# A change to a kernel

A Trainium2 kernel in Tile for eight cores. Each change is traced through the code before it is run; then its result is given, and at the end why.

## The inputs

From the reference program:

~~~python
D_MODEL = 1024
BATCH = 1
SEQ = 1024
DEPTH = 2
CHUNK = 64
Q_BLOCK = 128
A_WIDTH = D_MODEL // 2
CONV_WIDTH = 31
B_WIDTH = D_MODEL // 2
LRU_BLOCKS = 8
LRU_BLOCK_DIM = B_WIDTH // LRU_BLOCKS
LRU_CONV_WIDTH = 4
LRU_C = 8.0
IN_WIDTH = 2 * A_WIDTH + 2 * B_WIDTH
DIFF_HEADS = D_MODEL // 128
DIFF_HEAD_DIM = 64
DIFF_V_DIM = 2 * DIFF_HEAD_DIM
QK_WIDTH = DIFF_HEADS * 2 * DIFF_HEAD_DIM
V_WIDTH = DIFF_HEADS * DIFF_V_DIM
ROPE_THETA = 10000.0
D_FF = ((8 * D_MODEL // 3 + 255) // 256) * 256
LN_EPS = 1e-5
DN_ALPHA = (2 * DEPTH) ** 0.25
DN_BETA = (8 * DEPTH) ** -0.25
N_EVEN = (DEPTH + 1) // 2
N_ODD = DEPTH // 2
NEG_INF = -1e30
kernel_name = 'hybrid_conv_lru_diffattn_streaming_encoder'
~~~

The reference program's inputs, by name, type and shape, before any split over the cores:

~~~text
x: bfloat16 [1, 1024, 1024]
even_w_in: bfloat16 [1, 1024, 2048]
even_b_in: bfloat16 [1, 2048]
even_conv_w: bfloat16 [1, 31, 512]
even_conv_b: bfloat16 [1, 512]
even_cnorm_g: bfloat16 [1, 512]
even_cnorm_b: bfloat16 [1, 512]
even_lru_conv_w: bfloat16 [1, 4, 512]
even_lru_conv_b: bfloat16 [1, 512]
even_w_a: bfloat16 [1, 8, 64, 64]
even_b_a: bfloat16 [1, 512]
even_w_x: bfloat16 [1, 8, 64, 64]
even_b_x: bfloat16 [1, 512]
even_lru_lambda: bfloat16 [1, 512]
even_w_out: bfloat16 [1, 1024, 1024]
odd_w_qkv: bfloat16 [1, 1024, 3072]
odd_lambda_q1: bfloat16 [1, 64]
odd_lambda_k1: bfloat16 [1, 64]
odd_lambda_q2: bfloat16 [1, 64]
odd_lambda_k2: bfloat16 [1, 64]
odd_subln_g: bfloat16 [1, 128]
odd_w_out: bfloat16 [1, 1024, 1024]
mix_ln_g: bfloat16 [2, 1024]
mix_ln_b: bfloat16 [2, 1024]
ffn_w_gate: bfloat16 [2, 1024, 2816]
ffn_w_up: bfloat16 [2, 1024, 2816]
ffn_w_down: bfloat16 [2, 2816, 1024]
ffn_ln_g: bfloat16 [2, 1024]
ffn_ln_b: bfloat16 [2, 1024]
~~~

## The kernel

This version passes the check below. Lines that stand in the diff are not repeated here, as marked.

~~~python
import contextlib
import math
import ml_dtypes
import numpy as np
import concourse.bass as bass
from concourse import mybir
from concourse.kernels.custom_comms.mesh import tile_mesh_allgather_device, tile_mesh_alltoall_device
from concourse.libnrt import (
    TRN2_NUM_CORES_PER_NODE,
    PhysicalAddress,
    get_dma_mask_from_physical,
    logical_to_physical_core_id,
)
AF = mybir.ActivationFunctionType
OP = mybir.AluOpType
AX = mybir.AxisListType
BF = mybir.dt.bfloat16
F32 = mybir.dt.float32
NODE = TRN2_NUM_CORES_PER_NODE
GROUPS = [list(range(8))]
ALL = ("core_a", "core_b", "hbm")
ALPHA = 4.0**0.25
EPS = 1e-5
LAMBDA_INIT = 0.8 - 0.6 * math.exp(-0.3)
NEG = -30000.0
def input_shard_spec():
    return {
        "even_conv_w": (None, None, ALL),
        "even_conv_b": (None, ALL),
        "even_lru_conv_w": (None, None, ALL),
        "even_lru_conv_b": (None, ALL),
        "even_w_a": (None, ALL, None, None),
        "even_b_a": (None, ALL),
        "even_w_x": (None, ALL, None, None),
        "even_b_x": (None, ALL),
        "even_lru_lambda": (None, ALL),
        "ffn_w_gate": (None, None, "hbm"),
        "ffn_w_up": (None, None, "hbm"),
        "ffn_w_down": (None, "hbm", None),
    }
def pair_send(tc, cc, sem, dst, src):
    counts = set()
    for arm in tc.SwitchCoreId([mybir.EngineType.Pool], n=4 * NODE):
        lg = arm.logical % NODE
        pd = logical_to_physical_core_id(lg ^ 1, arm.node_id_4 & 1, trn_type="TRN2")
        pa = PhysicalAddress.from_phys(pd)
        mask = get_dma_mask_from_physical(arm.pa.phys, pd)
        cc.remote_dma_fused(
            [
                bass.RemoteDMATransfer(
                    dma_engine_mask=mask,
                    srcs=[src],
                    dsts=[bass.Dst(dst, rid=arm.pa.rid, pnc=pa.pnc, write_sem=sem.sem)],
                    alu_op=bass.HOSTGEN_ALU_COPY,
                )
            ]
        )
# ... lines 58 to 63 stand in the diff
    ang = np.concatenate([ang, ang, ang, ang], axis=-1).T
    return np.cos(ang).astype(ml_dtypes.bfloat16), np.sin(ang).astype(ml_dtypes.bfloat16)
def const_mats():
    ident = np.eye(128, dtype=np.float32)
    rot = np.zeros((128, 128), np.float32)
    for m in range(2):
        for d in range(32):
            rot[m * 64 + d + 32, m * 64 + d] = -1.0
            rot[m * 64 + d, m * 64 + d + 32] = 1.0
    ones = np.full((128, 128), 1.0 / 512, np.float32)
    maskl = np.zeros((128, 128), np.float32)
    maskr = np.zeros((128, 64), np.float32)
    augk = np.zeros((128, 2, 128), np.float32)
    maug = np.zeros((128, 128), np.float32)
    for m in range(2):
        maskl[m * 64, 0:64] = 1.0
        maskr[m * 64, :] = NEG
        augk[m * 64, :, :] = 1.0
# ... lines 82 to 93 stand in the diff
    sin_d = nc.inline_tensor(sin_np, name="sin_c")
    with contextlib.ExitStack() as es:
        const = es.enter_context(tc.sbuf_pool(name="const", bufs=1))
        wpool = es.enter_context(tc.sbuf_pool(name="wpool", bufs=1))
        big = es.enter_context(tc.sbuf_pool(name="big", bufs=1))
        wk = es.enter_context(tc.sbuf_pool(name="wk", bufs=2))
        ps = es.enter_context(tc.psum_pool(name="ps", bufs=8))
        m0 = tc.sbuf_pool(name="m0", bufs=1)
# ... lines 102 to 115 stand in the diff
        win_src = ins["even_w_in"][0].rearrange("(k p) (s c) -> p k s c", p=128, s=4)
        nc.sync.dma_start(out=xs[0][:], in_=xsrc[:, 0, :, :])
        for s in (1, 0, 3, 2):
            nc.sync.dma_start(out=win[:, :, s, :], in_=win_src[:, :, s, bass.ds(pid * 64, 64)])
        for j in range(1, 4):
# ... lines 121 to 140 stand in the diff
        bdi = mp.tile([128, 128], BF, name="bdi")
        nc.vector.memset(bdr[:], 0.0)
        nc.vector.memset(bdi[:], 0.0)
        for h in range(2):
# ... lines 145 to 150 stand in the diff
        for i, nm in enumerate(["mix_ln_g", "mix_ln_b", "ffn_ln_g", "ffn_ln_b"]):
            nc.sync.dma_start(out=stage2[i * 16 : i * 16 + 16, :], in_=ins[nm][:, :].rearrange("l (k c) -> (l k) c", c=128))
        cgb16 = const.tile([128, 2, 4], BF, name="cgb16")
        nc.sync.dma_start(out=cgb16[:, 0, :], in_=ins["even_cnorm_g"][0].rearrange("(q j) -> q j", j=4))
        nc.sync.dma_start(out=cgb16[:, 1, :], in_=ins["even_cnorm_b"][0].rearrange("(q j) -> q j", j=4))
        wout0 = wpool.tile([128, 2, 4, 1024], BF, name="wout0", tag="wout")
        for s in range(2):
            nc.sync.dma_start(
                out=wout0[:, 1 - s], in_=ins["even_w_out"][0, 512 * (1 - s) : 512 * (2 - s), :].rearrange("(q j) n -> q j n", j=4)
            )
        def load_ffn(l):
# ... lines 162 to 180 stand in the diff
            nc.sync.dma_start(out=wqkv[:, :, s, :], in_=qkv_src[:, :, s, bass.ds(pid * 128, 128)])
        cosT = const.tile([128, 1024], BF, name="cosT")
        sinT = const.tile([128, 1024], BF, name="sinT")
        nc.sync.dma_start(out=cosT[:], in_=cos_d[:, :])
        nc.sync.dma_start(out=sinT[:], in_=sin_d[:, :])
        lv = const.tile([128, 4, 64], BF, name="lv")
        for i, nm in enumerate(["odd_lambda_q1", "odd_lambda_k1", "odd_lambda_q2", "odd_lambda_k2"]):
            nc.sync.dma_start(out=lv[:, i, :], in_=ins[nm][:, :].to_broadcast([128, 64]))
        subg16 = const.tile([128, 1], BF, name="subg16")
# ... lines 190 to 307 stand in the diff
        nc.vector.tensor_copy(lng[:], pt2[:, 0:64])
        cgb = const.tile([128, 2, 4], F32, name="cgb")
        nc.vector.tensor_copy(cgb[:], cgb16[:])
        pm = bank("pm")
        for j in range(4):
            nc.tensor.matmul(pm[:, 0:128], ones, catY[:, j, :], start=(j == 0), stop=(j == 3))
        dY = mp.tile([128, 4, 128], BF, name="dY")
        nc.vector.tensor_tensor(dY[:], catY[:], pm[:, 0:128].unsqueeze(1).to_broadcast([128, 4, 128]), OP.subtract)
        sq = mp.tile([128, 4, 128], BF, name="sq")
        nc.scalar.activation(sq[:], dY[:], AF.Square)
        pv = bank("pv")
        for j in range(4):
            nc.tensor.matmul(pv[:, 0:128], ones, sq[:, j, :], start=(j == 0), stop=(j == 3))
        rsd = mp.tile([128, 128], F32, name="rsd")
        nc.scalar.activation(rsd[:], pv[:, 0:128], AF.Sqrt, bias=epsT[:])
        nc.vector.reciprocal(rsd[:], rsd[:])
        nc.vector.tensor_tensor(dY[:], dY[:], rsd[:].unsqueeze(1).to_broadcast([128, 4, 128]), OP.mult)
# ... lines 325 to 338 stand in the diff
            for h in range(2):
                nc.vector.bn_stats(st_[:, h, :], o[h][:])
            mv = wk.tile([128, 2], F32, name="lnmv")
            nc.vector.bn_aggr(mv[:], st_[:].rearrange("p a b -> p (a b)"))
            ve = wk.tile([128, 1], F32, name="lnve")
            nc.vector.tensor_scalar(ve[:], mv[:, 1:2], EPS, None, OP.add)
            rs = wk.tile([128, 2], F32, name="lnrs")
            nc.gpsimd.tensor_tensor(rs[:, 0:1], ve[:], nhalf[:, 0:1], OP.pow)
            nc.vector.scalar_tensor_tensor(rs[:, 1:2], mv[:, 0:1], -1.0, rs[:, 0:1], OP.mult, OP.mult)
            return mv[:, 0:1], rs[:, 0:1], rs[:, 1:2]
        def layer_norm(o):
            mu, rs, nm = ln_stats(o)
            xh = wk.tile([128, 1024], BF, name="lnxh")
            nc.vector.tensor_scalar(xh[:, 0:512], o[0][:], mu, rs, OP.subtract, OP.mult)
            nc.scalar.activation(xh[:, 512:1024], o[1][:], AF.Identity, bias=nm, scale=rs)
            return xh
        def transpose_rows(xh, nm, l, dst):
            gi = (0 if nm == "mix_ln" else 32) + l * 8
            for q in range(2):
                tpb = bank("tpx", (128, 4, 128), BF)
                for k in range(4 * q, 4 * q + 4):
                    nc.tensor.transpose(tpb[:, k % 4, :], xh[:, k * 128 : k * 128 + 128], ident)
                for k in range(4 * q, 4 * q + 4):
                    g = lng[:, gi + k : gi + k + 1]
                    b = lng[:, gi + 16 + k : gi + 17 + k]
                    if k % 2:
# ... lines 365 to 377 stand in the diff
            recv = big.tile([128, 1024], BF, name="recv")
            send = big.tile([128, 1024], BF, name="send")
            hT = big.tile([128, 11, 2, 128], BF, name="hT")
# ... lines 381 to 387 stand in the diff
                for i, ww in enumerate((wg, wu)):
                    for k in range(8):
                        nc.tensor.matmul(
                            pgs[m][:, i, 0], ww[k][:, m * 128 : m * 128 + 128], xT2[:, 0, k, :], start=(k == 0), stop=(k == 7)
                        )
            for m in range(11):
                if m < early:
                    pg = pgs[m]
                    for i, ww in enumerate((wg, wu)):
                        for k in range(8):
                            nc.tensor.matmul(
                                pg[:, i, 1], ww[k][:, m * 128 : m * 128 + 128], xT2[:, 1, k, :], start=(k == 0), stop=(k == 7)
                            )
                else:
                    pg = bank("pg", (128, 2, 2, 128))
                    for i, ww in enumerate((wg, wu)):
                        for k in range(8):
                            nc.tensor.matmul(pg[:, i], ww[k][:, m * 128 : m * 128 + 128], xT2[:, :, k, :], start=(k == 0), stop=(k == 7))
                sl = wk.tile([128, 2, 128], F32, name="sl")
                nc.scalar.activation(sl[:], pg[:, 0], AF.Silu)
                nc.vector.tensor_tensor(hT[:, m], sl[:], pg[:, 1], OP.mult)
            po = proj_out([(hT[:, m, 1, :], wd[m]) for m in range(11)], "pp")
            nc.scalar.copy(send[:, 0:512], po[0][:])
            nc.vector.tensor_copy(send[:, 512:1024], po[1][:])
# ... lines 412 to 422 stand in the diff
        xh = layer_norm(o0)
# ... lines 424 to 431 stand in the diff
                cc.remote_dma_broadcast_einops(
                    xall[j][:], x2T[:, 2 * j : 2 * j + 2, :].rearrange("p a b -> p (a b)"), remote_sem=cc.sems[j], repeat="R p f -> S p R f"
                )
                for j in range(4)
            ]
            for j in range(4):
                cc.wait_inc(cc.sems[j], incs[j], acquire=[xall[j][:]])
        lamt = const.tile([128, 2, 64], F32, name="lamt")
        lams = const.tile([128, 4], F32, name="lams")
        nc.vector.tensor_tensor(lamt[:, 0, :], lv[:, 0, :], lv[:, 1, :], OP.mult)
        nc.vector.tensor_tensor(lamt[:, 1, :], lv[:, 2, :], lv[:, 3, :], OP.mult)
        nc.vector.reduce_sum(lams[:, 0:2], lamt[:], axis=AX.X)
        nc.scalar.activation(lams[:, 2:4], lams[:, 0:2], AF.Exp)
        nlam = const.tile([128, 1], F32, name="nlam")
        nc.vector.tensor_tensor(nlam[:], lams[:, 3:4], lams[:, 2:3], OP.subtract)
        nc.vector.tensor_scalar(nlam[:], nlam[:], -LAMBDA_INIT, None, OP.add)
        subg = const.tile([128, 1], F32, name="subg")
        nc.vector.tensor_scalar(subg[:], subg16[:], 1.0 - LAMBDA_INIT, None, OP.mult)
        at = tc.sbuf_pool(name="at", bufs=1, reuse_waits="tile")
        ap = at.__enter__()
        pq = [bank(f"pq{h}") for h in range(2)]
        pk = [bank(f"pk{h}") for h in range(2)]
        pvv = [bank(f"pv{h}", (128, 4, 128)) for h in range(2)]
        for k in range(8):
            xk = xall[k // 2][:, :, (k % 2) * 128 : (k % 2) * 128 + 128]
            for dst, s in ((pq, 0), (pk, 1)):
                for h in range(2):
                    nc.tensor.matmul(dst[h][:], wqkv[:, k, s, :], xk[:, 4 * h : 4 * h + 4, :], start=(k == 0), stop=(k == 7))
            for t in range(8):
                nc.tensor.matmul(
                    pvv[t // 4][:, t % 4, :],
                    xk[:, t, :],
                    wqkv[:, k, 2, :],
                    start=(k == 0 and t % 4 == 0),
                    stop=(k == 7),
                    skip_group_check=True,
                )
        v1 = ap.tile([128, 8, 132], BF, name="v1")
        nc.vector.memset(v1[:, :, 128:129], 1.0)
        for h in range(2):
            nc.scalar.copy(v1[:, 4 * h : 4 * h + 4, 0:128], pvv[h][:])
        qT = ap.tile([128, 1024], BF, name="qT")
        kT = ap.tile([128, 1024], BF, name="kT")
        for src, dst, scale in ((pk, kT, 1.0), (pq, qT, 0.125)):
            for h in range(2):
                c = slice(h * 512, h * 512 + 512)
                raw = ap.tile([128, 512], BF, name="rraw", bufs=2)
                nc.scalar.activation(raw[:], src[h][:], AF.Identity, scale=scale)
                prot = bank("prot")
                nc.tensor.matmul(prot[:], rotm, raw[:], start=True, stop=True)
                t1 = ap.tile([128, 512], BF, name="rt1", bufs=2)
                nc.gpsimd.tensor_tensor(t1[:], raw[:], cosT[:, c], OP.mult)
                t2 = ap.tile([128, 512], BF, name="rt2", bufs=2)
                nc.vector.tensor_tensor(t2[:], prot[:], sinT[:, c], OP.mult)
                nc.vector.tensor_tensor(dst[:, c], t1[:], t2[:], OP.add)
        oT = ap.tile([128, 8, 128], BF, name="oT")
        augs, PTs = {}, {}
        def scores_max(qb):
            n = (qb + 1) * 128
            qc = slice(qb * 128, qb * 128 + 128)
            maug = ap.tile([128, 128], BF, name="maug", bufs=3)
            nc.gpsimd.tensor_copy(maug[:], cmat[:, 832:960])
            nmx = ap.tile([128, 2, 2], F32, name="nmx", bufs=3)
            npc = (n + 511) // 512
            for c0 in range(npc):
                w = min(512, n - c0 * 512)
                last = c0 == npc - 1
                scs = [bank("sc") for m in range(2)]
                for m in range(2):
                    r = slice(m * 64, m * 64 + 64)
                    nc.tensor.matmul(scs[m][:, 0:w], qT[r, qc], kT[r, c0 * 512 : c0 * 512 + w], start=True, stop=not last, skip_group_check=True)
                for m in range(2):
                    r = slice(m * 64, m * 64 + 64)
                    if last:
                        nc.tensor.matmul(scs[m][:, w - 64 : w], maskl[r, :], maskr[r, :], start=False, stop=True, skip_group_check=True)
                for m in range(2):
                    nc.vector.reduce_max(nmx[:, m, c0 : c0 + 1], scs[m][:, 0:w], axis=AX.X, negate=True)
            mview = maug[:].rearrange("p (m c) -> p m c", m=2)[:, :, 0:1]
            if npc == 1:
                nc.vector.tensor_copy(mview, nmx[:, :, 0:1])
            else:
                nc.vector.tensor_tensor(mview, nmx[:, :, 0:1], nmx[:, :, 1:2], OP.min)
            pa = bank("pa", (128, 128), BF)
            nc.tensor.transpose(pa[:], maug[:], ident)
            augs[qb] = ap.tile([128, 128], BF, name="aug", bufs=3)
            nc.vector.tensor_copy(augs[qb][:], pa[:])
        def probs(qb):
            qc = slice(qb * 128, qb * 128 + 128)
            aug = augs.pop(qb)
            PT = PTs[qb] = ap.tile([128, 2, 8, 128], BF, name="PT", bufs=3)
            for g in range(0, qb + 1, 4):
                gn = min(4, qb + 1 - g)
                st2 = [bank(f"st{m}", (128, 4, 128)) for m in range(2)]
                for i in range(gn):
                    kb = g + i
                    for m in range(2):
                        r = slice(m * 64, m * 64 + 64)
                        nc.tensor.matmul(st2[m][:, i, :], kT[r, kb * 128 : kb * 128 + 128], qT[r, qc], start=True, stop=False)
                    for m in range(2):
                        r = slice(m * 64, m * 64 + 64)
                        nc.tensor.matmul(st2[m][:, i, :], augk[1 if kb == qb else 0][r, :], aug[r, :], start=False, stop=True)
                for m in range(2):
                    nc.scalar.activation(PT[:, m, g : g + gn, :], st2[m][:, 0:gn, :], AF.Exp)
        def values(qb):
            PT = PTs.pop(qb)
            po = bank("poa", (128, 2, 129))
            for m in range(2):
                for kb in range(qb + 1):
                    nc.tensor.matmul(po[:, m, :], PT[:, m, kb, :], v1[:, kb, 0:129], start=(kb == 0), stop=(kb == qb))
            rl = ap.tile([128, 2], F32, name="rl", bufs=2)
            nc.vector.reciprocal(rl[:].unsqueeze(2), po[:, :, 128:129])
            nc.vector.tensor_scalar(rl[:, 1:2], rl[:, 1:2], nlam[:], None, OP.mult)
            o1 = ap.tile([128, 128], F32, name="o1", bufs=2)
            nc.scalar.activation(o1[:], po[:, 0, 0:128], AF.Identity, scale=rl[:, 0:1])
            od = ap.tile([128, 128], F32, name="od", bufs=2)
            nc.vector.scalar_tensor_tensor(od[:], po[:, 1, 0:128], rl[:, 1:2], o1[:], OP.mult, OP.add)
            ss = ap.tile([128, 1], F32, name="ss", bufs=2)
            nc.scalar.activation(o1[:], od[:], AF.Square, accum_out=ss[:])
            nc.gpsimd.tensor_scalar(ss[:], ss[:], 1.0 / 128, EPS, OP.mult, OP.add)
            nc.gpsimd.tensor_tensor(ss[:], ss[:], nhalf[:, 0:1], OP.pow)
            on = ons[qb] = ap.tile([128, 128], BF, name="on", bufs=3)
            nc.vector.tensor_scalar(on[:], od[:], ss[:], None, OP.mult)
        def values_t(qb):
            pot = bank("pot", (128, 128), BF)
            nc.tensor.transpose(pot[:], ons.pop(qb)[:], ident)
            nc.vector.tensor_scalar(oT[:, qb, :], pot[:], subg[:], None, OP.mult)
        ons = {}
        seq = [3, 7, 6, 5, 4, 2, 1, 0]
        stages = [scores_max, probs, values, values_t]
        lag = [0, 2, 3, 4]
        for i in range(len(seq) + lag[-1]):
            for f, d in zip(stages, lag):
                if 0 <= i - d < len(seq):
# ... lines 565 to 577 stand in the diff
            src = of[j // 2][:, (j % 2) * 256 : (j % 2) * 256 + 256]
            if j % 2:
# ... lines 580 to 592 stand in the diff
~~~

## The check

Each version is built for the chip and then run in the instruction-level simulator with its race detector on. The run must end, and the outputs must be finite and agree with the reference within bounds. A version can fail by a data race, a semaphore race, a deadlock, NaN or inf, wrong values, a read of memory that it has not written, or a refusal by the build. The simulator fills memory that was never written with NaN and refuses most reads of bytes that still belong to an earlier tile. Tile gives a tile its slot at its first write; tiles of one tag take their slots in the order in which the code first writes them, while other ready work may be reordered; a deadlock over slots is found when the kernel is built. The race detector takes semaphore waits and drains, with what follows from them, as order. Queue order serves between TensorE's matmuls and transposes, except in the row-tile case below; on another engine it does not order a compute instruction's write after an earlier compute instruction's read, whatever the distance. It also counts as data races, when nothing orders them, two engines on one PSUM bank and 32-partition quadrant, reads included; two matmuls from different row tiles of one tiling mode into one bank and quadrant; and two Pool instructions in which different Q7 cores both read or both write the same 16 partitions, the cores being counted from each operand's start partition. A wait on an engine's compute instruction covers its earlier compute instructions. Most reads of SBUF or PSUM bytes last written under another tensor's name are refused, padding included.

## Change 1, to the kernel above

~~~diff
--- before.py
+++ after.py
@@ -58,6 +58,34 @@
         counts.add(bin(mask).count("1"))
     (n,) = counts
     cc.wait_inc(sem, n, acquire=[dst])
+def send_first(tc, cc, dsts, srcs):
+    n = 0
+    for arm in tc.SwitchCoreId([mybir.EngineType.Pool], n=4 * NODE):
+        lg = arm.logical % NODE
+        r = lg % 8
+        if r == 0:
+            cc.wait_entry_barrier(synchronizes=[])
+            for j, dst in enumerate(dsts):
+                n = 0
+                for q in range(1, 8):
+                    ps = logical_to_physical_core_id(lg + q, arm.node_id_4 & 1, trn_type="TRN2")
+                    n += bin(get_dma_mask_from_physical(ps, arm.pa.phys)).count("1")
+                cc.wait_inc(cc.sems[j], n, acquire=[dst])
+            continue
+        pd = logical_to_physical_core_id(lg - r, arm.node_id_4 & 1, trn_type="TRN2")
+        pa = PhysicalAddress.from_phys(pd)
+        mask = get_dma_mask_from_physical(arm.pa.phys, pd)
+        for j, dst in enumerate(dsts):
+            cc.remote_dma_fused(
+                [
+                    bass.RemoteDMATransfer(
+                        dma_engine_mask=mask,
+                        srcs=[srcs[j]],
+                        dsts=[bass.Dst(dst[:, r, :], rid=arm.pa.rid, pnc=pa.pnc, write_sem=cc.sems[j].sem)],
+                        alu_op=bass.HOSTGEN_ALU_COPY,
+                    )
+                ]
+            )
 def rope_tables():
     inv = 10000.0 ** (-np.arange(0, 64, 2, dtype=np.float32) / 64)
     ang = np.arange(1024, dtype=np.float32)[:, None] * inv[None, :].astype(np.float32)
@@ -82,12 +110,13 @@
         augk[m * 64 + 1, 1, 64:128] = 1.0
         maug[0:64, m * 64 + 1] = NEG
     istack = np.concatenate([np.eye(64), np.eye(64)], axis=0).astype(np.float32)
-    parts = [ident, rot, ones, maskl, maskr, augk.reshape(128, 256), maug, istack]
+    parts = [ident, rot, ones, maskl, maskr, augk.reshape(128, 256), maug, istack, ALPHA * ident]
     return np.concatenate(parts, axis=1).astype(ml_dtypes.bfloat16)
 def kernel(tc, ins, outs):
     nc = tc.nc
     out = outs[0]
     pid = nc.sync.partition_id()
+    pidg = nc.gpsimd.partition_id()
     cmat_d = nc.inline_tensor(const_mats(), name="cmat_c")
     cos_np, sin_np = rope_tables()
     cos_d = nc.inline_tensor(cos_np, name="cos_c")
@@ -102,14 +131,15 @@
         mp = m0.__enter__()
         def bank(name, shape=(128, 512), dt=F32):
             return ps.tile(list(shape), dt, tag="bank", name=name)
-        cmat = const.tile([128, 1024], BF, name="cmat")
-        nc.scalar.dma_start(out=cmat[:], in_=cmat_d[:, :])
+        cmat = const.tile([128, 1152], BF, name="cmat")
+        nc.scalar.dma_start(out=cmat[:, 0:128], in_=cmat_d[:, 0:128])
         ident = cmat[:, 0:128]
         rotm = cmat[:, 128:256]
         ones = cmat[:, 256:384]
         maskl = cmat[:, 384:512]
         maskr = cmat[:, 512:576]
         augk = [cmat[:, 576:704], cmat[:, 704:832]]
+        alphai = cmat[:, 1024:1152]
         xsrc = ins["x"][0].rearrange("(t p) (j c) -> p j t c", p=128, c=256)
         xs = [big.tile([128, 8, 256], BF, name=f"xs{j}") for j in range(4)]
         win = mp.tile([128, 8, 4, 64], BF, name="win")
@@ -121,20 +151,22 @@
             nc.sync.dma_start(out=xs[j][:], in_=xsrc[:, j, :, :])
         stage = mp.tile([48, 128], BF, name="stage")
         nc.vector.memset(stage[:], 0.0)
-        nc.scalar.dma_start(out=stage[0:31, 0:64], in_=ins["even_conv_w"][0])
-        nc.scalar.dma_start(out=stage[0:30, 64:128], in_=ins["even_conv_w"][0, 1:31, :])
+        nc.scalar.dma_start(out=stage[1:32, 0:64], in_=ins["even_conv_w"][0])
+        nc.scalar.dma_start(out=stage[0:31, 64:128], in_=ins["even_conv_w"][0])
         bin_src = ins["even_b_in"][0].rearrange("(s c) -> s c", s=4)
-        nc.sync.dma_start(
-            out=stage[35:39, :].rearrange("s (h c) -> s h c", h=2),
-            in_=bin_src[:, bass.ds(pid * 64, 64)].unsqueeze(1).to_broadcast([4, 2, 64]),
+        nc.gpsimd.dma_start(
+            out=stage[36:40, :].rearrange("s (h c) -> s h c", h=2),
+            in_=bin_src[:, bass.ds(pidg * 64, 64)].unsqueeze(1).to_broadcast([4, 2, 64]),
         )
+        binr = mp.tile([1, 2, 64], BF, name="binr")
+        nc.gpsimd.dma_start(out=binr[:], in_=bin_src[0:2, bass.ds(pidg * 64, 64)].unsqueeze(0))
         nc.scalar.dma_start(
-            out=stage[31:35, :].rearrange("s (h c) -> s h c", h=2),
+            out=stage[32:36, :].rearrange("s (h c) -> s h c", h=2),
             in_=ins["even_lru_conv_w"][0].unsqueeze(1).to_broadcast([4, 2, 64]),
         )
         for i, nm in enumerate(["even_conv_b", "even_lru_conv_b", "even_b_a", "even_b_x", "even_lru_lambda"]):
             (nc.gpsimd if i % 2 else nc.scalar).dma_start(
-                out=stage[39 + i : 40 + i, :].rearrange("s (h c) -> s h c", h=2),
+                out=stage[40 + i : 41 + i, :].rearrange("s (h c) -> s h c", h=2),
                 in_=ins[nm][:, :].unsqueeze(1).to_broadcast([1, 2, 64]),
             )
         bdr = mp.tile([128, 128], BF, name="bdr")
@@ -145,6 +177,7 @@
             c = slice(h * 64, h * 64 + 64)
             nc.gpsimd.dma_start(out=bdr[c, c], in_=ins["even_w_a"][0, 0])
             nc.scalar.dma_start(out=bdi[c, c], in_=ins["even_w_x"][0, 0])
+        nc.sync.dma_start(out=cmat[:, 128:1152], in_=cmat_d[:, 128:1152])
         xown = mp.tile([128, 1024], BF, name="xown")
         nc.sync.dma_start(out=xown[:], in_=ins["x"][0, bass.ds(pid * 128, 128), :])
         stage2 = const.tile([64, 128], BF, name="stage2")
@@ -162,19 +195,148 @@
             wg = [wpool.tile([128, 1408], BF, name=f"wg{k}") for k in range(8)]
             wu = [wpool.tile([128, 1408], BF, name=f"wu{k}") for k in range(8)]
             wd = [wpool.tile([128, 1024], BF, name=f"wd{k}") for k in range(11)]
-            for k in range(8):
-                nc.sync.dma_start(out=wg[k][:], in_=ins["ffn_w_gate"][l, k * 128 : k * 128 + 128, :])
-                nc.sync.dma_start(out=wu[k][:], in_=ins["ffn_w_up"][l, k * 128 : k * 128 + 128, :])
-            for k in range(11):
-                nc.sync.dma_start(out=wd[k][:], in_=ins["ffn_w_down"][l, k * 128 : k * 128 + 128, :])
-            return wg, wu, wd
-        ffn0 = load_ffn(0)
+            def part(lo, hi):
+                for k in range(lo, min(hi, 8)):
+                    nc.sync.dma_start(out=wg[k][:], in_=ins["ffn_w_gate"][l, k * 128 : k * 128 + 128, :])
+                    nc.sync.dma_start(out=wu[k][:], in_=ins["ffn_w_up"][l, k * 128 : k * 128 + 128, :])
+                for k in range(max(lo - 8, 0), hi - 8):
+                    nc.sync.dma_start(out=wd[k][:], in_=ins["ffn_w_down"][l, k * 128 : k * 128 + 128, :])
+            return (wg, wu, wd), part
+        ffn0, ffn0_part = load_ffn(0)
+        ffn0_part(0, 5)
+        nhalf = const.tile([128, 8], F32, name="nhalf")
+        nc.vector.memset(nhalf[:], -0.5)
+        epsT = const.tile([128, 1], F32, name="epsT")
+        nc.vector.memset(epsT[:], EPS)
+        acc = [[bank(f"acc{p}{h}") for h in range(2)] for p in range(2)]
+        chv = mp.tile([128, 48], F32, name="chv")
+        hv = mp.tile([128, 48], F32, name="hv")
+        diag = mp.tile([128, 4, 128], BF, name="diag")
+        taps = mp.tile([128, 16, 2, 64], BF, name="taps")
+        sp = mp.tile([128, 2], F32, name="sp")
+        istack = cmat[:, 960:1024]
+        onesr = mp.tile([1, 512], BF, name="onesr")
+        nc.vector.memset(onesr[:], 1.0)
+        for k in range(8):
+            tp = bank("tp", (128, 8, 128), BF)
+            for t in range(8):
+                nc.tensor.transpose(tp[:, t, :], xs[k // 2][:, t, (k % 2) * 128 : (k % 2) * 128 + 128], ident)
+            xt = mp.tile([128, 8, 128], BF, name="xt", tag="xt", bufs=3)
+            nc.vector.tensor_copy(xt[:, 0:4, :], tp[:, 0:4, :])
+            nc.scalar.copy(xt[:, 4:8, :], tp[:, 4:8, :])
+            for p in range(2):
+                for h in range(2):
+                    nc.tensor.matmul(
+                        acc[p][h][:], win[:, k, 2 * p : 2 * p + 2, :], xt[:, 4 * h : 4 * h + 4, :], start=(k == 0), stop=(k == 7 and p == 1)
+                    )
+                if k == 7 and p == 0:
+                    for h in range(2):
+                        nc.tensor.matmul(acc[0][h][:], binr[:], onesr[:], start=False, stop=True)
+            if k == 1:
+                pt = bank("pst", (128, 128), BF)
+                nc.tensor.transpose(pt[:, 0:48], stage[:], ident[0:48, 0:48])
+                nc.vector.tensor_copy(chv[:], pt[:, 0:48])
+                nc.vector.tensor_scalar(hv[:], chv[:], 0.5, None, OP.mult)
+                nc.scalar.activation(sp[:, 0:1], chv[:, 44:45], AF.Softplus, scale=-1.0)
+                nc.vector.tensor_scalar(sp[:, 1:2], sp[:, 0:1], -4.0, None, OP.mult)
+                nc.vector.tensor_scalar(sp[:, 0:1], sp[:, 0:1], 4.0, None, OP.mult)
+                tapc = hv[:, 0:32].rearrange("p (e r) -> p e r", r=2)
+                for r, eng in ((0, nc.gpsimd), (1, nc.vector)):
+                    eng.tensor_tensor(
+                        taps[:, :, r, :],
+                        istack.unsqueeze(1).to_broadcast([128, 16, 64]),
+                        tapc[:, :, 1 - r : 2 - r].to_broadcast([128, 16, 64]),
+                        OP.mult,
+                    )
+                for i in range(4):
+                    nc.vector.tensor_scalar(diag[:, i, :], ident, chv[:, 32 + i : 33 + i], None, OP.mult)
+        BBG, BR, CB, LCB = [chv[:, 38 + i : 39 + i] for i in range(4)]
+        BA2, BX2 = hv[:, 42:43], hv[:, 43:44]
+        A = mp.tile([128, 528], BF, name="A")
+        nc.vector.memset(A[:, 0:15], 0.0)
+        rp = mp.tile([128, 515], BF, name="rp")
+        nc.vector.memset(rp[0:64, 0:3], 0.0)
+        tg = mp.tile([64, 2, 256, 2], F32, name="tg")
+        z = mp.tile([128, 512], F32, name="z")
+        z2 = mp.tile([128, 512], F32, name="z2")
+        for h in range(2):
+            nc.scalar.activation(tg[:, h].rearrange("c u p -> c (u p)"), acc[0][h][64:128, :], AF.Tanh, scale=0.5)
+            for p in range(2):
+                av_ = acc[0][h][0:64, :].rearrange("c (u p) -> c u p", p=2)
+                nc.vector.scalar_tensor_tensor(
+                    A[p * 64 : p * 64 + 64, 15 + 256 * h : 271 + 256 * h], tg[:, h, :, p], 1.0, av_[:, :, p], OP.add, OP.mult
+                )
+        for h in range(2):
+            hp = slice(h * 64, h * 64 + 64)
+            nc.scalar.activation(rp[hp, 3:515], acc[1][h][64:128, :], AF.Identity, bias=BR[64:128])
+        nc.gpsimd.tensor_copy(rp[64:128, 0:3], rp[0:64, 512:515])
+        for h in range(2):
+            hp = slice(h * 64, h * 64 + 64)
+            nc.scalar.activation(z[hp, :], acc[1][h][0:64, :], AF.Identity, bias=BBG[0:64])
+        pxc = bank("pxc")
+        for k in range(4):
+            nc.tensor.matmul(pxc[:], diag[:, k, :], rp[:, k : k + 512], start=(k == 0), stop=(k == 3))
+        xb = mp.tile([128, 512], BF, name="xb")
+        nc.vector.tensor_scalar(xb[:], pxc[:], LCB, None, OP.add)
+        py = bank("py")
+        pr = bank("pr")
+        pi = bank("pi")
+        def conv(lo, hi):
+            for e in range(lo, hi):
+                nc.tensor.matmul(py[:], taps[:, e], A[:, e : e + 512], start=(e == 0), stop=(e == 15))
+        conv(0, 4)
+        nc.tensor.matmul(pr[:], bdr[:], xb[:], start=True, stop=True)
+        nc.tensor.matmul(pi[:], bdi[:], xb[:], start=True, stop=True)
+        conv(4, 16)
+        rg = mp.tile([128, 512], F32, name="rg")
+        ig = mp.tile([128, 512], F32, name="ig")
+        th = mp.tile([128, 512], F32, name="th")
+        av = mp.tile([128, 512], F32, name="av")
+        st = mp.tile([128, 512], F32, name="st")
+        nc.scalar.activation(rg[:], pr[:], AF.Tanh, bias=BA2, scale=0.5)
+        nc.scalar.activation(av[:], rg[:], AF.Exp, bias=sp[:, 1:2], scale=sp[:, 1:2])
+        nc.scalar.activation(th[:], rg[:], AF.Tanh, bias=sp[:, 0:1], scale=sp[:, 0:1])
+        nc.scalar.activation(ig[:], pi[:], AF.Tanh, bias=BX2, scale=0.5)
+        nc.vector.tensor_tensor(st[:], av[:], av[:], OP.mult)
+        nc.vector.scalar_tensor_tensor(st[:], st[:], 1.0, th[:], OP.add, OP.mult)
+        C0 = math.sqrt(2.0 / math.pi)
+        nc.gpsimd.tensor_tensor(z2[:], z[:], z[:], OP.mult)
+        nc.gpsimd.tensor_scalar(z2[:], z2[:], 0.044715 * C0, C0, OP.mult, OP.add)
+        nc.gpsimd.tensor_tensor(z2[:], z2[:], z[:], OP.mult)
+        nc.scalar.activation(z2[:], z2[:], AF.Tanh)
+        nc.scalar.activation(st[:], st[:], AF.Sqrt)
+        nc.gpsimd.tensor_scalar(z2[:], z2[:], 1.0, None, OP.add)
+        gz = z2
+        nc.gpsimd.tensor_tensor(gz[:], z2[:], z[:], OP.mult)
+        cp = mp.tile([128, 512], F32, name="cp", tag="th")
+        zero = mp.tile([128, 512], F32, name="zero", tag="rg")
+        nc.gpsimd.memset(zero[64:128, :], 0.0)
+        nc.vector.tensor_tensor_scan(cp[64:128, :], av[64:128, :], zero[64:128, :], 1.0, OP.mult, OP.add)
+        nc.vector.scalar_tensor_tensor(ig[:], ig[:], 1.0, xb[:], OP.add, OP.mult)
+        nc.vector.tensor_tensor(ig[:], ig[:], st[:], OP.mult)
+        yaT = mp.tile([64, 512, 2], BF, name="yaT")
+        nc.scalar.activation(yaT[:, :, 0], py[0:64, :], AF.Identity, bias=CB[0:64])
+        nc.vector.tensor_scalar(yaT[:, :, 1], py[64:128, :], CB[64:128], None, OP.add)
+        hs = mp.tile([128, 512], F32, name="hs")
+        hini = mp.tile([128, 1], F32, name="hini")
+        ybT = mp.tile([64, 1024], BF, name="ybT")
+        nc.vector.tensor_tensor_scan(hs[:], av[:], ig[:], 0.0, OP.mult, OP.add)
+        nc.vector.tensor_copy(hini[64:128, :], hs[0:64, 511:512])
+        nc.vector.scalar_tensor_tensor(hs[64:128, :], cp[64:128, :], hini[64:128, :], hs[64:128, :], OP.mult, OP.add)
+        for h in range(2):
+            hp = slice(h * 64, h * 64 + 64)
+            nc.vector.scalar_tensor_tensor(ybT[:, h * 512 : h * 512 + 512], hs[hp, :], 0.25, gz[hp, :], OP.mult, OP.mult)
+        catB = big.tile([128, 4, 128], BF, name="catB")
+        catY = big.tile([128, 4, 128], BF, name="catY")
+        A2A = "R (p j) (S f) -> S (R p) j f"
+        tile_mesh_alltoall_device(tc, catY[:], yaT[:].rearrange("c u p -> c (u p)"), A2A, {"p": 16, "j": 4}, replica_groups=GROUPS)
+        tile_mesh_alltoall_device(tc, catB[:], ybT[:], A2A, {"p": 16, "j": 4}, replica_groups=GROUPS)
+        nc.gpsimd.tensor_copy(ffn0[0][5][0:1, 0:1], catB[0:1, 0, 0:1])
+        ffn0_part(5, 19)
         gb = {}
-        for nm in ["mix_ln_g", "mix_ln_b", "ffn_ln_g", "ffn_ln_b"]:
-            for l in range(2):
-                t = const.tile([128, 1024], BF, name=f"{nm}{l}", tag=nm)
-                nc.sync.dma_start(out=t[:], in_=ins[nm][l : l + 1, :].to_broadcast([128, 1024]))
-                gb[nm, l] = t
+        for nm in ["ffn_ln_g", "ffn_ln_b"]:
+            t = gb[nm] = const.tile([128, 1024], BF, name=f"{nm}1")
+            nc.sync.dma_start(out=t[:], in_=ins[nm][1:2, :].to_broadcast([128, 1024]))
         wqkv = wpool.tile([128, 8, 3, 128], BF, name="wqkv")
         qkv_src = ins["odd_w_qkv"][0].rearrange("(k p) (s c) -> p k s c", p=128, s=3)
         for s in range(3):
@@ -190,118 +352,6 @@
         nc.sync.dma_start(out=subg16[:], in_=ins["odd_subln_g"][0].rearrange("(p o) -> p o", o=1))
         wout1 = wpool.tile([128, 8, 1024], BF, name="wout1", tag="wout")
         nc.sync.dma_start(out=wout1[:], in_=ins["odd_w_out"][0].rearrange("(k p) n -> p k n", p=128))
-        nhalf = const.tile([128, 8], F32, name="nhalf")
-        nc.vector.memset(nhalf[:], -0.5)
-        epsT = const.tile([128, 1], F32, name="epsT")
-        nc.vector.memset(epsT[:], EPS)
-        acc = [bank(f"acc{s}") for s in range(4)]
-        order = [1, 0, 3, 2]
-        chv = mp.tile([128, 48], F32, name="chv")
-        diag = mp.tile([128, 4, 128], BF, name="diag")
-        diag2 = mp.tile([128, 16, 64], BF, name="diag2")
-        sp4 = mp.tile([128, 1], F32, name="sp4")
-        istack = cmat[:, 960:1024]
-        for k in range(8):
-            tp = bank("tp", (128, 8, 128), BF)
-            for t in range(8):
-                nc.tensor.transpose(tp[:, t, :], xs[k // 2][:, t, (k % 2) * 128 : (k % 2) * 128 + 128], ident)
-            xt = mp.tile([128, 8, 128], BF, name="xt", tag="xt", bufs=3)
-            nc.vector.tensor_copy(xt[:, 0:4, :], tp[:, 0:4, :])
-            nc.scalar.copy(xt[:, 4:8, :], tp[:, 4:8, :])
-            for s in order:
-                for h in range(2):
-                    nc.tensor.matmul(
-                        acc[s][h * 64 : h * 64 + 64, :], win[:, k, s, :], xt[:, 4 * h : 4 * h + 4, :], start=(k == 0), stop=(k == 7)
-                    )
-            if k == 4:
-                pt = bank("pst", (128, 128), BF)
-                nc.tensor.transpose(pt[:, 0:48], stage[:], ident[0:48, 0:48])
-                nc.vector.tensor_copy(chv[:], pt[:, 0:48])
-                nc.scalar.activation(sp4[:], chv[:, 43:44], AF.Softplus, scale=-1.0)
-                nc.vector.tensor_scalar(sp4[:], sp4[:], 4.0, None, OP.mult)
-            if k >= 4:
-                for i in range(4 * (k - 4), 4 * (k - 3)):
-                    nc.vector.tensor_scalar(diag2[:, i, :], istack, chv[:, 2 * i : 2 * i + 1], None, OP.mult)
-                nc.vector.tensor_scalar(diag[:, k - 4, :], ident, chv[:, 27 + k : 28 + k], None, OP.mult)
-        BV, BG, BBG, BR, CB, LCB, BA, BX = [chv[:, 35 + i : 36 + i] for i in range(8)]
-        sg = mp.tile([128, 512], F32, name="sg")
-        nc.scalar.activation(sg[:], acc[1][:], AF.Sigmoid, bias=BG)
-        rp = mp.tile([128, 515], BF, name="rp")
-        nc.vector.memset(rp[0:64, 0:3], 0.0)
-        nc.scalar.activation(rp[:, 3:515], acc[3][:], AF.Identity, bias=BR)
-        A = [mp.tile([128, 544], BF, name=f"A{h}") for h in range(2)]
-        nc.vector.memset(A[0][0:64, 0:30], 0.0)
-        for h in range(2):
-            hp = slice(h * 64, h * 64 + 64)
-            nc.vector.scalar_tensor_tensor(A[h][0:64, 30:542], acc[0][hp, :], BV[hp], sg[hp, :], OP.add, OP.mult)
-            if h:
-                nc.vector.tensor_copy(A[1][0:64, 0:30], A[0][0:64, 512:542])
-            nc.vector.tensor_copy(A[h][64:128, 0:541], A[h][0:64, 1:542])
-            nc.vector.memset(A[h][64:128, 541:542], 0.0)
-        nc.vector.tensor_copy(rp[64:128, 0:3], rp[0:64, 512:515])
-        pxc = bank("pxc")
-        for k in range(4):
-            nc.tensor.matmul(pxc[:], diag[:, k, :], rp[:, k : k + 512], start=(k == 0), stop=(k == 3))
-        xb = mp.tile([128, 512], BF, name="xb")
-        nc.vector.tensor_scalar(xb[:], pxc[:], LCB, None, OP.add)
-        py = bank("py")
-        pr = bank("pr")
-        pi = bank("pi")
-        def taps(lo, hi):
-            for i in range(lo, hi):
-                for h in range(2):
-                    nc.tensor.matmul(py[h * 64 : h * 64 + 64, :], diag2[:, i, :], A[h][:, 2 * i : 2 * i + 512], start=(i == 0), stop=(i == 15))
-        taps(0, 4)
-        nc.tensor.matmul(pr[:], bdr[:], xb[:], start=True, stop=True)
-        nc.tensor.matmul(pi[:], bdi[:], xb[:], start=True, stop=True)
-        taps(4, 16)
-        rg = mp.tile([128, 512], F32, name="rg")
-        ig = mp.tile([128, 512], F32, name="ig")
-        th = mp.tile([128, 512], F32, name="th")
-        nc.scalar.activation(rg[:], pr[:], AF.Sigmoid, bias=BA)
-        nc.scalar.activation(th[:], rg[:], AF.Tanh, scale=sp4[:])
-        nc.scalar.activation(ig[:], pi[:], AF.Sigmoid, bias=BX)
-        z = mp.tile([128, 512], F32, name="z")
-        z2 = mp.tile([128, 512], F32, name="z2")
-        nc.scalar.activation(z[:], acc[2][:], AF.Identity, bias=BBG)
-        nc.scalar.activation(z2[:], acc[2][:], AF.Square, bias=BBG)
-        C0 = math.sqrt(2.0 / math.pi)
-        nc.gpsimd.tensor_scalar(z2[:], z2[:], 0.044715 * C0, C0, OP.mult, OP.add)
-        nc.gpsimd.tensor_tensor(z2[:], z2[:], z[:], OP.mult)
-        nc.scalar.activation(z2[:], z2[:], AF.Tanh)
-        st = mp.tile([128, 512], F32, name="st")
-        nc.vector.tensor_scalar(st[:], th[:], 2.0**-100, None, OP.max)
-        nc.scalar.activation(st[:], st[:], AF.Sqrt)
-        nc.gpsimd.tensor_scalar(z2[:], z2[:], 0.5, 0.5, OP.mult, OP.add)
-        gz = z2
-        nc.gpsimd.tensor_tensor(gz[:], z2[:], z[:], OP.mult)
-        rc = mp.tile([128, 512], F32, name="rc")
-        nc.vector.tensor_scalar(rc[:], th[:], 1.0, None, OP.add)
-        nc.vector.reciprocal(rc[:], rc[:])
-        av = mp.tile([128, 512], F32, name="av")
-        nc.vector.tensor_scalar(av[:], rc[:], 2.0, -1.0, OP.mult, OP.add)
-        uu = mp.tile([128, 512], F32, name="uu", tag="rg")
-        nc.vector.tensor_tensor(ig[:], ig[:], xb[:], OP.mult)
-        nc.vector.scalar_tensor_tensor(uu[:], rc[:], 2.0, ig[:], OP.mult, OP.mult)
-        nc.vector.tensor_tensor(uu[:], uu[:], st[:], OP.mult)
-        yaT = mp.tile([64, 1024], BF, name="yaT")
-        nc.scalar.activation(yaT[:, 0:512], py[0:64, :], AF.Identity, bias=CB[0:64])
-        nc.scalar.activation(yaT[:, 512:1024], py[64:128, :], AF.Identity, bias=CB[64:128])
-        hs = mp.tile([128, 512], F32, name="hs", tag="sg")
-        hini = mp.tile([128, 1], F32, name="hini")
-        ybT = mp.tile([64, 1024], BF, name="ybT")
-        nc.vector.tensor_tensor_scan(hs[0:64, :], av[0:64, :], uu[0:64, :], 0.0, OP.mult, OP.add)
-        nc.vector.tensor_copy(hini[64:128, :], hs[0:64, 511:512])
-        nc.vector.tensor_tensor_scan(hs[64:128, :], av[64:128, :], uu[64:128, :], hini[64:128, :], OP.mult, OP.add)
-        nc.vector.tensor_tensor(ybT[:, 0:512], hs[0:64, :], gz[0:64, :], OP.mult)
-        nc.vector.tensor_tensor(ybT[:, 512:1024], hs[64:128, :], gz[64:128, :], OP.mult)
-        catB = big.tile([128, 4, 128], BF, name="catB")
-        catY = big.tile([128, 4, 128], BF, name="catY")
-        A2A = "R (p j) (S f) -> S (R p) j f"
-        tile_mesh_alltoall_device(tc, catY[:], yaT[:], A2A, {"p": 16, "j": 4}, replica_groups=GROUPS)
-        tile_mesh_alltoall_device(tc, catB[:], ybT[:], A2A, {"p": 16, "j": 4}, replica_groups=GROUPS)
-        xoa = mp.tile([128, 1024], BF, name="xoa")
-        nc.gpsimd.tensor_scalar(xoa[:], xown[:], ALPHA, None, OP.mult)
         pt2 = bank("pst2", (128, 128), BF)
         nc.tensor.transpose(pt2[:, 0:64], stage2[:], ident[0:64, 0:64])
         lng = const.tile([128, 64], F32, name="lng")
@@ -325,14 +375,21 @@
         catA = big.tile([128, 4, 128], BF, name="catA")
         for j in range(4):
             nc.scalar.activation(catA[:, j, :], dY[:, j, :], AF.Silu, scale=cgb[:, 0, j : j + 1], bias=cgb[:, 1, j : j + 1])
-        def proj_out(chunks, name, adds=(), split=0):
+        def proj_out(chunks, name, adds=(), split=0, resid=None):
             o = [bank(f"{name}{h}") for h in range(2)]
-            todo = [(ident, a) for a in adds] + list(chunks)
+            todo = [(alphai, a) for a in adds] + list(chunks)
             split += len(adds)
             steps = [(i, h) for i in range(split) for h in range(2)] + [(i, h) for h in range(2) for i in range(split, len(todo))]
             for i, h in steps:
                 lhsT, w = todo[i]
-                nc.tensor.matmul(o[h][:], lhsT, w[:, h * 512 : h * 512 + 512], start=(i == 0), stop=(i == len(todo) - 1))
+                nc.tensor.matmul(
+                    o[h][:], lhsT, w[:, h * 512 : h * 512 + 512], start=(i == 0), stop=(i == len(todo) - 1), skip_group_check=True
+                )
+                if i == 0 and resid is not None:
+                    for k in range(4):
+                        nc.tensor.matmul(
+                            o[h][:, k * 128 : k * 128 + 128], resid[:, 4 * h + k, :], alphai, start=False, stop=False, skip_group_check=True
+                        )
             return o
         def ln_stats(o):
             st_ = wk.tile([128, 2, 6], F32, name="lnst")
@@ -365,13 +422,6 @@
                         nc.scalar.activation(dst[:, k, :], tpb[:, k % 4, :], AF.Identity, bias=b, scale=g)
                     else:
                         nc.vector.tensor_scalar(dst[:, k, :], tpb[:, k % 4, :], g, b, OP.mult, OP.add)
-        def residual(xh, nm, l):
-            t = wk.tile([128, 1024], F32, name="resf", bufs=1)
-            r = wk.tile([128, 1024], BF, name="resid")
-            nc.gpsimd.tensor_tensor(t[:], xh[:], gb[nm + "_g", l][:], OP.mult)
-            nc.gpsimd.tensor_tensor(t[:], t[:], gb[nm + "_b", l][:], OP.add)
-            nc.gpsimd.tensor_scalar(r[:], t[:], ALPHA, None, OP.mult)
-            return r
         def ffn(l, w, xh):
             wg, wu, wd = w
             xT2 = big.tile([128, 2, 8, 128], BF, name="xT2")
@@ -381,7 +431,6 @@
             transpose_rows(xh, "mix_ln", l, xT2[:, 0])
             with tc.collective(replica_groups=GROUPS, shared_outs=[xT2[:, 1]], sems=1, stream=f"x{l}") as cc:
                 pair_send(tc, cc, cc.sems[0], xT2[:, 1], xT2[:, 0])
-            r = residual(xh, "mix_ln", l)
             early = 2
             pgs = [bank("pg", (128, 2, 2, 128)) for _ in range(early)]
             for m in range(early):
@@ -412,11 +461,11 @@
             with tc.collective(replica_groups=GROUPS, shared_outs=[recv[:]], sems=1, stream=f"r{l}") as cc:
                 pair_send(tc, cc, cc.sems[0], recv[:], send[:])
             chunks = [(hT[:, m, 0, :], wd[m]) for m in range(11)]
-            return proj_out([(ident, r)] + chunks[:8] + [(ident, recv)] + chunks[8:], "po")
+            return proj_out(chunks[:8] + [(ident, recv)] + chunks[8:], "po", resid=xT2[:, 0])
         o0 = proj_out(
-            [(catB[:, j, :], wout0[:, 1, j, :]) for j in range(4)] + [(catA[:, j, :], wout0[:, 0, j, :]) for j in range(4)],
+            [(catA[:, j, :], wout0[:, 0, j, :]) for j in range(4)] + [(catB[:, j, :], wout0[:, 1, j, :]) for j in range(4)],
             "o0",
-            adds=[xoa],
+            adds=[xown],
             split=4,
         )
         m0.__exit__(None, None, None)
@@ -424,8 +473,8 @@
         xh = layer_norm(ffn(0, ffn0, xh))
         x2T = big.tile([128, 8, 128], BF, name="x2T")
         transpose_rows(xh, "ffn_ln", 0, x2T)
-        r2_0 = residual(xh, "ffn_ln", 0)
-        ffn1 = load_ffn(1)
+        ffn1, ffn1_part = load_ffn(1)
+        ffn1_part(0, 19)
         xall = [big.tile([128, 8, 256], BF, name=f"xs{j}") for j in range(4)]
         with tc.collective(replica_groups=GROUPS, shared_outs=[t[:] for t in xall], sems=4) as cc:
             incs = [
@@ -565,13 +614,15 @@
                     f(seq[i - d])
         oAll = ap.tile([128, 8, 128], BF, name="oAll")
         tile_mesh_alltoall_device(tc, oAll[:], oT[:], replica_groups=GROUPS)
-        o1p = proj_out([(oAll[:, k, :], wout1[:, k, :]) for k in range(8)], "o1", adds=[r2_0])
+        o1p = proj_out([(oAll[:, k, :], wout1[:, k, :]) for k in range(8)], "o1", resid=x2T)
         at.__exit__(None, None, None)
         xh = layer_norm(o1p)
+        yall = [big.tile([128, 8, 256], BF, name=f"xs{j}") for j in range(4)]
+        for t in yall:
+            nc.gpsimd.memset(t[:], 0.0)
         of = ffn(1, ffn1, xh)
         mu, rs, nm = ln_stats(of)
         yo = big.tile([128, 4, 256], BF, name="yo")
-        yall = [big.tile([128, 8, 256], BF, name=f"xs{j}") for j in range(4)]
         osrc = out[0].rearrange("(r p) (j c) -> p j r c", p=128, c=256)
         for j in range(4):
             c = slice(j * 256, j * 256 + 256)
@@ -580,13 +631,10 @@
                 nc.vector.tensor_scalar(yo[:, j, :], src, mu, rs, OP.subtract, OP.mult)
             else:
                 nc.scalar.activation(yo[:, j, :], src, AF.Identity, bias=nm, scale=rs)
-            nc.vector.tensor_tensor(yo[:, j, :], yo[:, j, :], gb["ffn_ln_g", 1][:, c], OP.mult)
-            nc.vector.tensor_tensor(yo[:, j, :], yo[:, j, :], gb["ffn_ln_b", 1][:, c], OP.add)
-        with tc.collective(replica_groups=GROUPS, shared_outs=[t[:] for t in yall], sems=4) as cc:
-            incs = [
-                cc.remote_dma_broadcast_einops(yall[j][:], yo[:, j, :], remote_sem=cc.sems[j], repeat="R p f -> S p R f") for j in range(4)
-            ]
-            for j in range(4):
-                cc.wait_inc(cc.sems[j], incs[j], acquire=[yall[j][:]])
+            nc.vector.tensor_tensor(yo[:, j, :], yo[:, j, :], gb["ffn_ln_g"][:, c], OP.mult)
+            nc.vector.tensor_tensor(yo[:, j, :], yo[:, j, :], gb["ffn_ln_b"][:, c], OP.add)
+        with tc.collective(replica_groups=GROUPS, shared_outs=[t[:] for t in yall], sems=4, stream="out") as cc:
+            send_first(tc, cc, [t[:] for t in yall], [yo[:, j, :] for j in range(4)])
         for j in range(4):
-            nc.sync.dma_start(out=osrc[:, j, :, :], in_=yall[j][:])
+            nc.sync.dma_start(out=osrc[:, j, 0, :], in_=yo[:, j, :])
+            nc.sync.dma_start(out=osrc[:, j, 1:8, :], in_=yall[j][:, 1:8, :])
~~~

### Trace

1. The hunks, in order.
- `send_first` is new: one `SwitchCoreId`, core r=0 waits on four semaphores, the other cores send into `dst[:, r, :]`.
- `const_mats`/`cmat` grow to 1152 columns, with `alphai` at 1024:1152 and the load split in two; `pidg` is added.
- `stage` rows move and `binr` is new.
- `load_ffn` is split into parts, and the front end moves earlier.
- The front end becomes `acc[p][h]`, `hv`, `taps`, one `A`, `tg`, `cp` (tag th), `zero` (tag rg), with new gate, scan and output formulas. Three operations land on Pool: half of `taps`, the `rp` boundary copy, and the `zero` memset.
- A one-element copy gates the `wg[5]` load of `ffn0_part(5, 19)`; only the second-layer `ffn_ln_g` and `ffn_ln_b` remain in `gb`.
- `proj_out` takes `resid`; `residual` goes.
- `yall` is memset early and the output is gathered on core 0.

2. Constants. Widths are 128+128+128+128+64+256+128+64+128 = 1152. `istack` is at 960:1024 and `alphai` at 1024:1152. The two loads cover 0:128 and 128:1152. This closes.

3. `stage` columns after the transpose: taps 0:32, LRU conv 32:36, in-bias 36:40, then 40 to 44. `BBG`=38 and `BR`=39 are s=2 and s=3; `CB`=40, `LCB`=41, `BA2`=42, `BX2`=43, lambda 44. Row 0 of the left half and row 31 of the right half stay zero from the memset. All match.

4. Are the convolution phases right? `A[p*64+c, 15+u]` holds a[2u+p]. For output t=2v+r, column e+v holds a[2v-30+2e+p], so tap i = 2e+p-r. `taps[:, :, r]` takes `hv` column 2e+1-r; the left half of column n is w[n-1], the right half w[n].
- e=0, r=1: left 0, right w[0].
- e=7, r=0: left w[14], right w[15].
- e=15, r=0: left w[30], right 0.
All correct. The last read column is 15+511=526, written by h=1. The 0.5 in `hv` cancels the 2 of tanh+1.

5. Bias by matmul: `binr[:], onesr[:]` has K=1 and follows the k=7, p=0 matmuls with `start=False, stop=True`. Those had stop False because p==0. This is a full-height group followed by a one-row matmul starting at the same row, not two row tiles of one tiling mode. Each `acc[p][h]` has its own bank.

6. Gate algebra. With R=tanh, `av` = exp(-4s(R+1)) = exp(-8s·sigmoid). `th` = tanh(4s(R+1)) = (1-a²)/(1+a²), so `(st+1)*th` = 1-a². `ig` carries a factor 2 and `gz` a factor 2, and 0.25 removes both. `sp[:, 1:2]` is formed from `sp[:, 0:1]` before the latter is scaled. The second half adds `cp*hini`, the cumulative product times the carry. Values agree.

7. Tags. `cp` shares `th`, whose last reader is the `st` product above it; `zero` shares `rg`, whose readers `av` and `th` stand above. Both are written and read only at 64:128. No slot cycle and no stale name.

8. Which Pool instructions start away from partition 0? Two compute instructions are new:
`nc.gpsimd.tensor_copy(rp[64:128, 0:3], rp[0:64, 512:515])`
`nc.gpsimd.memset(zero[64:128, :], 0.0)`.
Under the check, cores are counted from the operand's start. So in both, core 0 writes 64-79, core 1 80-95, up to core 3 at 112-127. A 128-partition Pool operation writes 64-79 with core 4 and 112-127 with core 7. Different cores write the same 16 partitions, so a wait between the instructions is required.

9. Is there such a wait for the `rp` copy? The Pool write before it is `taps[:, :, 0]`, over 128 partitions. The copy waits for ACT's `rp[0:64, 3:515]`, which waits for TensorE's `acc[1][0]`. That TensorE work does not read `taps`; the conv matmuls come later. The Pool write after it is `z2 = z*z`, which waits for ACT's two `z` activations. Those read `acc[1][h]` and `chv` and need nothing of the copy's output; `pxc`, its consumer, is not upstream of `z`. So no printed data dependency orders the copy against either neighbour.

10. Is there one for the memset? In code order it follows `nc.gpsimd.tensor_tensor(gz[:], z2[:], z[:], OP.mult)`. The memset needs only the slot of `rg`, whose accessors are ACT instructions. None of them waits for the `gz` product. The product writes 64-79 with core 4, the memset with core 0. If the memset is moved earlier, it meets another member of the 128-partition `z2` chain, and no data joins the two.

11. Does queue order cover this? The Trainium skill's GPSIMD page says consecutive Pool instructions are not a barrier between the Q7 cores: a core starts instruction N+1 once its own share of N is done. A dependency tracker that goes by bytes sees none here, because `rp`, `zero`, `taps` and `z2` are different tensors. The overlap is in cores and partitions only. In the version before, the carry copy was `nc.vector.tensor_copy(rp[64:128, 0:3], ...)` and there was no `zero` tile; the operands of its printed Pool compute instructions start at 0. The suspicion stands.

12. Prefetch gate: `ffn0[0][5][0:1, 0:1]` is written from `catB`, then overwritten by the `wg[5]` load as a tracked write after write. `part(0,5)` loads k 0-4; `part(5,19)` loads k 5-7 and wd 0-10. This closes.

13. Residuals. `resid[:, 4*h+k, :]` as stationary with `alphai` moving returns the token rows times alpha. The start matmul over the full bank precedes them. `x2T` and `xT2[:, 0]` are still live, and `xown` with `alphai` replaces `xoa`. The bf16 rounding of alpha is about 1e-4. Dropped `gb` tiles had no other printed readers.

14. Output gather. Core 0 waits for the sum over q=1..7 of the mask bits from each sender to itself, the same mask the sender uses. `dst[:, r, :]` and `yo[:, j, :]` are both [128, 256]. The memsets write all of `yall` before the collective that lists it in `shared_outs`. On cores 1 to 7 the output is finite but incomplete; whether the check compares those cores cannot be told from the printed lines. Core 0 writes `yo` in row 0 and received rows 1:8, which is correct for its rank.

15. Weighing. The arithmetic, banks and tags hold. The faults met first are the Pool writes starting at partition 64 beside unordered 128-partition Pool writes: the `rp` copy against `taps` and `z2`, then the `zero` memset against `gz`. They do not depend on the schedule, since no printed wait joins them in either order. The remaining doubt is whether the builder adds a wait there and what is compared on the other cores. The forecast is a data race on Pool.

Verdict before the run: it fails with a data race (chance of passing: 32 in 100).

### Result

The version passed the check.

## Why change 1 passed

A near version read memory that it had not written, or went out of bounds:

~~~text
concourse.bass_interp.WorkerFailure: Worker process crashed during simulation: 2 (exit code 1), 3 (exit code 1), 4 (exit code 1), 5 (exit code 1), 6 (exit code 1), 7 (exit code 1), 8 (exit code 1)
Worker 2 raised RuntimeError: Attempt to read data for sbuf tensor xs0_4172 (id: 271) accessed memory that's potentially conflicting with
- xs0_2013 (line 478, id: 149)
(The other workers' errors are in this exception's `raised`, and on stderr.)
~~~

From that version to this one:

~~~diff
--- before.py
+++ after.py
@@ -618,8 +618,10 @@
         at.__exit__(None, None, None)
         xh = layer_norm(o1p)
+        yall = [big.tile([128, 8, 256], BF, name=f"xs{j}") for j in range(4)]
+        for t in yall:
+            nc.gpsimd.memset(t[:], 0.0)
         of = ffn(1, ffn1, xh)
         mu, rs, nm = ln_stats(of)
         yo = big.tile([128, 4, 256], BF, name="yo")
-        yall = [big.tile([128, 8, 256], BF, name=f"xs{j}") for j in range(4)]
         osrc = out[0].rearrange("(r p) (j c) -> p j r c", p=128, c=256)
         for j in range(4):
~~~

On cores 1 to 7 nobody ever sends into `yall`: `send_first` aims every transfer at the core with r = 0. Yet all eight cores run `nc.sync.dma_start(out=osrc[:, j, 1:8, :], in_=yall[j][:, 1:8, :])`. The tiles share the names `xs{j}` with `xall`, so those bytes would still be `xall`'s. The check's rule decides: most reads of SBUF or PSUM bytes last written under another tensor's name are refused, this DMA's among them.

`nc.gpsimd.memset(t[:], 0.0)` writes each of the four tiles under the new name first. The near version differs only in lacking that memset and allocating `yall` later. Its message says so: workers 2 to 8 crash, and worker 2's read of `xs0_4172` conflicts with `xs0_2013`, the `xall` tile: the message's line 478 is the `xall = [...]` line by the hunk numbers of the diff. Worker 1, likely the core with r = 0, is not in the list: peers fill its rows 1 to 7.

The wait does not help the seven. The count is announced in the r == 0 arm and the join pads the others to it, but that brings a count, not bytes.

The Pool pairs that the trace blamed drew no report. Which waits, if any, order them is not pinned by the pass, and that says nothing about the chip.

The trace in hindsight. Step 11 left a gap, and step 15 built on it. "A dependency tracker that goes by bytes sees none here" is true of such a tracker, but whether the builder adds any other wait is not printed, and Tile generates every semaphore. Step 15 then called the fault independent of schedule while conceding that the builder might add a wait. The core-mapping rule itself is real; the passing version still has those lines, and no run shows what orders them.

Step 1 undercounts the operations that land on Pool: `nc.gpsimd.tensor_tensor(z2[:], z[:], z[:], OP.mult)` replaces a ScalarE Square and is one more in the front end.

Step 10 holds, but it stopped early. The `rg` slot makes `zero`'s memset wait for ACT's `th`, hence for `pr`, `xb`, `pxc` and the `rp` copy, and in code order `pr` follows `conv(0, 4)`, which reads `taps`. So the memset is ordered after the copy, and after `taps` too if that TensorE order is kept; its neighbours in the `z2` chain stay open.

Step 14 came nearest to the real risk and saw finite output on cores 1 to 7. It did not say that these cores' DMA reads tiles named like `xall`, which the memsets alone make readable.

To carry over. When a broadcast to all cores becomes a gather to one, list which cores still read the receive tile and find a write under its own name on each. Do not forecast a Pool race on the assumption that the builder adds no wait.
